# A change to a kernel

A Trainium2 kernel in raw Bass. Each change is traced through the code before it is run; then its result is given, and at the end why.

## The inputs

From the reference program:

~~~python
D_MODEL = 1024
BATCH = 1
SEQ = 512
DEPTH = 2
N_HEADS = 16
HEAD_DIM = D_MODEL // N_HEADS
D_FF = -(-8 * D_MODEL // (3 * 256)) * 256
N_A_LAYERS = DEPTH // 2
N_B_LAYERS = DEPTH - N_A_LAYERS
BLOCK = 128
ROPE_THETA = 10000.0
NORM_EPS = 1e-6
DILATED_BRANCHES = ((128, 1), (512, 4), (2048, 16))
DEPTH_2 = 1
HG_HEADS = 4
HG_KDIM = 128
HG_VDIM = 128
HG_KWIDTH = HG_HEADS * HG_KDIM
HG_WIDTH = HG_HEADS * HG_VDIM
DA_HEADS = 4
DA_HEAD_DIM = 64
DA_WIDTH = DA_HEADS * 2 * DA_HEAD_DIM
MIX_WIDTH = HG_WIDTH + DA_WIDTH
IN_SIZES = (HG_KWIDTH, HG_KWIDTH, HG_WIDTH, HG_WIDTH, DA_WIDTH, DA_WIDTH, DA_WIDTH)
IN_WIDTH = sum(IN_SIZES)
D_FF_2 = -(-8 * D_MODEL // (3 * 256)) * 256
CHUNK = 64
Q_BLOCK = 128
EPS = 1e-6
N_MOD = 6
_drawn_inputs = setup_inputs
def setup_inputs(seed=0):
    out = dict(first_inputs(seed))
    for name, value in second_inputs(seed + 1).items():
        if name != "x":
            out[name + "_2"] = value
    return out
def setup_inputs(seed=0):
    import zlib
    import numpy as np
    out = dict(_drawn_inputs(seed))
    spreads = {}
    factors = {'norm_mix': 3.272,
     'norm_kv': 8.0,
     'norm_ffn': 2.922,
     'norm_final': 2.708,
     'b_ada_2': 4.443,
     'norm1_w_2': 7.539,
     'hgrn_gnorm_w_2': 8.0,
     'diff_lambda_k1_2': 4.634,
     'diff_lambda_q2_2': 64.0,
     'diff_lambda_k2_2': 64.0,
     'diff_subln_w_2': 64.0,
     'norm2_w_2': 8.0,
     'final_norm_w_2': 7.678}
    for name, (base, spread) in spreads.items():
        noise = np.random.default_rng([zlib.crc32(name.encode()), seed]).standard_normal(out[name].shape)
        drawn = base * np.exp(spread * noise) if base else spread * noise
        out[name] = __import__('jax').numpy.asarray(drawn.astype(out[name].dtype))
    for name, factor in factors.items():
        out[name] = (out[name] * factor).astype(out[name].dtype)
    return out
~~~

## The kernel

This version passes the check below. Parts that the changes do not touch are left out, as marked.

~~~python
from contextlib import ExitStack
import concourse.bass as bass
import numpy as np
from concourse import mybir
P = 128
S = 512
D = 1024
KT = D // P
NB = S // P
F = 2816
FT = F // P
PAIRS = 8
HG = 4
# ... lines 14 to 51 left out
        self.sem, self.base = sem, base
def wait(eng, signal, value):
    if isinstance(value, int) and value <= 0:
        return
    if isinstance(signal, Since):
        eng.wait_ge(signal.sem, value + signal.base)
    else:
        eng.wait_ge(signal, value)
class Units:
    def __init__(self, weights, count, body, ring, before, used, widths=None):
# ... lines 62 to 78 left out
def build(nc, a, out):
    ctx = ExitStack()
    with ctx:
# ... lines 82 to 90 left out
        def sem(name):
            return ctx.enter_context(nc.semaphore(name))
# ... lines 93 to 120 left out
        token_sum, token_var, token_log, token_root, token_rstd = (small[:, 34 + 4 * n:38 + 4 * n] for n in range(5))
        spread = [wada[:, :], tmps[:, 0:2].rearrange("p a b -> p (a b)"), tmps[:, 2:4].rearrange("p a b -> p (a b)")]
# ... lines 123 to 196 left out
        xin = layout(region)("xin", [P, NB, D], F32)
        ps = ctx.enter_context(nc.psum_tensor("ps", [P, 8, S], F32))
# ... lines 199 to 204 left out
        before, used = 0, [0] * 4
        for name, count, body, ring in (("qkv", 8, 3, 3), ("o_a", 2, 4, 4), ("gu0", 11, 4, 4), ("down0", 4, 6, 3),
# ... lines 207 to 218 left out
        U = {u.name: u for u in phases}
# ... lines 220 to 224 left out
        def load_units(sp, at1):
            for u in phases:
# ... lines 227 to 251 left out
                            swap_halves(sp, at1, t - 1, 0)
                    continue
                if u.first == 0 or u.name == "o_b":
                    for j in range(u.body):
                        if u.first == 0 and j == 1:
                            for b in (1, 3):
                                sp.wait_ge(x_in[b], 16)
                        if u.name == "o_b" and j == 1:
                            swap_halves(sp, at1, PAIRS - 2, 1)
                        if u.name == "o_b" and j == 3:
                            for i in range(2):
                                swap_halves(sp, at1, PAIRS - 1, i)
                            sp.wait_ge(at1.peaked, 2 * PAIRS)
                            sp.wait_ge(at1.cosined, 2 * PAIRS)
                        one(0, j)
                    start = 1
                with sp.Fori(start, u.count) as t:
                    for j in range(u.body):
                        one(t, j)
        def ahead(u, t, j, end):
            if end and u.last and j + 2 >= u.body:
                return None
            return (t, j + 2) if j + 2 < u.body else (t + 1, j + 2 - u.body)
        def split_hi(act, u, pos, freed=2):
            if pos is None:
                return
            t, j = pos
            s, n = u.slot(j), u.widths[j] * P
            act.wait_ge(landed[s], u.landings(t, j))
            wait(act, mm_done, u.number(t, j) - freed)
            act.activation(whi[:, s, 0:n], raw[:, s, 0:n], ACT.Copy).then_inc(hi_done, 1)
        def split_lo(eng, u, pos, in_turn=False):
            if pos is None:
                return
            t, j = pos
            s, n = u.slot(j), u.widths[j] * P
            eng.wait_ge(hi_done, u.number(t, j) + 1)
            if in_turn:
                eng.wait_ge(lo_done, u.number(t, j))
            eng.tensor_tensor(wlo[:, s, 0:n], raw[:, s, 0:n], whi[:, s, 0:n].bitcast(F32),
                              ALU.subtract).then_inc(lo_done, 1)
        def product(pe, u, t, j, bank, hi, lo, k0=0, start=True, stop=True, ready=None, midway=None, part=None,
                    late=None, read=None):
            pe.wait_ge(lo_done, u.number(t, j) + 1)
            s, n = u.slot(j), u.widths[j]
            for k in range(n) if part is None else part:
                w = slice(k * P, (k + 1) * P)
                if k == 5 and midway is not None:
                    midway()
                if k == n - 1 and late is not None:
                    late()
                if callable(ready):
                    ready(k0 + k)
                elif ready is not None:
                    wait(pe, ready, k0 + k + 1)
                pe.matmul(ps[:, bank], whi[:, s, w], hi[:, k0 + k], start=start and k == 0, stop=False)
                pe.matmul(ps[:, bank], whi[:, s, w], lo[:, k0 + k], start=False, stop=False)
                mm = pe.matmul(ps[:, bank], wlo[:, s, w], hi[:, k0 + k], start=False,
                               stop=stop and k == n - 1)
                if read is not None and k < n - 1:
                    mm.then_inc(read, 1)
            if k == n - 1:
                mm.then_inc(mm_done, 1)
        def hold(eng, signal, value):
            wait(eng, signal, value)
            if not isinstance(value, int):
                eng.sem_inc(held[eng], 1)
        def column(name, k, n=1):
            at = VEC[name][0]
            return vec[:, bass.ds(k + at, n)] if not isinstance(k, int) else vec[:, at + k:at + k + n]
        const_in = sem("const_in")
        stick_in = sem("stick_in")
        short = sem("short")
# ... lines 325 to 330 stand in the diff
        f_ready, f_turned, f_moved = sem("f_ready"), sem("f_turned"), sem("f_moved")
        f_late, f_early = sem("f_late"), sem("f_early")
        f_sum, f_rstd, f_root = Since(e_total, 3), Since(e_rstd, 10 + NB), Since(e_root, 4)
        class Residual:
            sems = [sem(f"r_{n}") for n in ("h_new", "x_hi", "x_lo", "squared", "added", "total", "root", "rstd")]
            counts = [0] * 8
            def __init__(self, summed=True, scaled=True, alone=True, added=KT):
                (self.h_new,
                 self.x_hi,
                 self.x_lo,
                 self.squared,
                 self.added,
                 self.total,
                 self.root,
                 self.rstd,
                 ) = (Since(s, n) for s, n in zip(Residual.sems, Residual.counts))
                more = (KT * summed, KT * scaled, KT * scaled, KT * alone, (added + 1) * alone, 1 * alone, 2, 4)
                Residual.counts = [n + m for n, m in zip(Residual.counts, more)]
        r0a, r0f = Residual(), Residual()
        r1a, r1f = Residual(), Residual(alone=False)
        r2a, r2f = Residual(added=KT - 1), Residual(scaled=False)
        def residual_hi(act, r, m, gain):
            if not isinstance(m, int) or m >= 2:
                wait(act, r.added, m)
            hold(act, r.h_new, m + 1)
            if gain is None:
                return
            act.activation(xh[:, m], h[:, m], ACT.Copy, scale=column(gain, m)).then_inc(r.x_hi.sem, 1)
        def raw_hi(act, r, m, scale):
            act.activation(xh[:, m], h[:, m], ACT.Copy, scale=scale[:, bass.ds(m, 1)]).then_inc(r.x_hi.sem, 1)
        def raw_lo(dve, r, m, scale):
            wait(dve, r.x_hi, m + 1)
            dve.scalar_tensor_tensor(xl[:, m], h[:, m], scale[:, bass.ds(m, 1)], xh[:, m].bitcast(F32),
                                     ALU.mult, ALU.subtract).then_inc(r.x_lo.sem, 1)
        def shift_high(act, n):
            act.wait_ge(ada_out, (1, 4)[n])
            act.activation(shifts[n][:, :, 0], mod[:, 24 * n:24 * n + KT], ACT.Copy).then_inc(shift_hi, 1)
        def shift_low(dve, n):
            dve.wait_ge(shift_hi, n + 1)
            dve.tensor_tensor(shifts[n][:, :, 1], mod[:, 24 * n:24 * n + KT], shifts[n][:, :, 0].bitcast(F32),
                              ALU.subtract).then_inc(shift_lo, 1)
        def shift_products(pe, u, n, bank):
            pe.wait_ge(shift_lo, n + 1)
            for j in range(2):
                pe.wait_ge(lo_done, u.number(0, j) + 1)
                for k in range(KT):
                    w = slice(k * P, (k + 1) * P)
                    for part in (whi, wlo):
                        mm = pe.matmul(ps[:, bank, 2 * j:2 * j + 2], part[:, u.slot(j), w], shifts[n][:, k, :],
                                       start=k == 0 and part is whi, stop=k == KT - 1 and part is wlo, skip_group_check=True)
                mm.then_inc(biased, 1)
        def biases(dve, n, bank, sign):
            dve.wait_ge(biased, 2 * n + 2)
            dve.tensor_copy(bias_parts, ps[:, bank, 0:4]).then_inc(bias_step, 1)
            dve.wait_ge(bias_step, 3 * n + 1)
            dve.tensor_scalar(bias[:, 0:1], bias_parts[:, 0:1], bias_parts[:, 1:2], sign, ALU.add, ALU.mult)\
               .then_inc(bias_step, 1)
            dve.tensor_scalar(bias[:, 1:2], bias_parts[:, 2:3], bias_parts[:, 3:4], 1.0, ALU.add, ALU.mult)\
               .then_inc(bias_step, 1)
        def residual_sq(act, r, m, par):
            act.activation(sq[par][:, :], h[:, m], ACT.Square).then_inc(r.squared.sem, 1)
        def residual_lo(dve, r, m, gain):
            if gain is None:
                return
            wait(dve, r.x_hi, m + 1)
            dve.scalar_tensor_tensor(xl[:, m], h[:, m], column(gain, m), xh[:, m].bitcast(F32),
                                     ALU.mult, ALU.subtract).then_inc(r.x_lo.sem, 1)
        def pool_squares(pool, r, prior, ada=None, tiles=KT):
            def load_ada(start, stop):
                for n in range(24 * ada + start, 24 * ada + min(stop, 24)):
                    wait(pool, ada_sum, n - 1)
                    pool.dma_start(ada_w[n % 2], a["ada"][n, :, :]).then_inc(ada_in[n % 2], 16)
# ... lines 403 to 408 left out
            for m in range(tiles):
# ... lines 410 to 413 left out
                pool.tensor_tensor(sqsum[:, :], sqsum[:, :], sq[m % 2][:, :], ALU.add).then_inc(r.added.sem, 1)
        def twin_squares_pool(pool):
# ... lines 416 to 421 left out
            for m in range(KT):
                load_ada(3 * m + 2, 3 * m + 5)
                if 1 <= m < KT - 1:
# ... lines 425 to 427 left out
                    for sums, latest in (plain, gained):
                        pool.tensor_tensor(sums, sums, latest, ALU.add).then_inc(twin_added, 1)
# ... lines 430 to 437 left out
        def refine(dve, r, bank, dst=None):
            refine_var(dve, r, bank)
            refine_rest(dve, r, dst)
        def refine_var(dve, r, bank):
            wait(dve, r.total, 1)
            dve.tensor_scalar(var[:, :], ps[:, bank], 1.0 / D, EPS, ALU.mult, ALU.add).then_inc(r.rstd.sem, 1)
        def refine_rest(dve, r, dst=None, guess=None):
# ... lines 445 to 453 left out
            dve.scalar_tensor_tensor(dst[:, :], var[:, :], 1.5, guess[:, :], ALU.add, ALU.mult)\
# ... lines 455 to 581 left out
        def res_act(act, u, r, gain, rooted=True, begun=0, ada=None, raw=None, extra=None, sooner=False):
            per = 1 if u.body == 4 else 3
            def body(t, end=False):
                for j in range(u.body):
                    if begun == 2 and sooner and leading(t):
                        if j % 2 == 0:
                            split_hi(act, u, (1, j // 2), freed=3)
                    elif not leading(t) or j >= begun:
                        split_hi(act, u, ahead(u, t, j, end))
# ... lines 591 to 613 left out
        def res_dve(dve, u, r, gain, modulation=None, ada=None, regain=None, refined=True, put_off=False, begun=0, banks=EARLY,
                    raw=None, extra=None, sooner=False):
            per = 1 if u.body == 4 else 3
            def body(t, end=False):
                for j in range(u.body):
                    if begun == 2 and sooner and leading(t):
                        if j % 2 == 0:
                            split_lo(dve, u, (1, j // 2))
                    elif not leading(t) or j >= begun:
                        split_lo(dve, u, ahead(u, t, j, end))
# ... lines 624 to 628 left out
                    if j % per == per - 1:
# ... lines 630 to 634 left out
                        if modulation is None:
                            dve.tensor_tensor(h[:, m], ps[:, bank], h[:, m], ALU.add).then_inc(r.h_new.sem, 1)
                        else:
                            dve.scalar_tensor_tensor(h[:, m], ps[:, bank], mod[:, bass.ds(m + modulation, 1)],
                                                     h[:, m], ALU.mult, ALU.add).then_inc(r.h_new.sem, 1)
# ... lines 640 to 704 left out
        def ffn_act(act, u, f, raw=False):
            def body(t):
                for j in range(4):
                    early = raw and leading(t) and j < 2
                    if not early:
                        split_hi(act, u, ahead(u, t, j, False))
# ... lines 711 to 725 left out
        def ffn_dve(dve, u, f, scaled=True, raw=False):
            def body(t):
                for j in range(4):
                    early = raw and leading(t) and j < 2
                    if not early:
                        split_lo(dve, u, ahead(u, t, j, False))
                    if j % 2:
# ... lines 733 to 745 left out
                        if early:
                            dve.scalar_tensor_tensor(tmp[2 + i][:, :], tmp[2 + i][:, :], bias[:, 1:2], tmp[i][:, :],
                                                     ALU.add, ALU.mult).then_inc(f.prod.sem, 1)
# ... lines 749 to 794 left out
        def ada_product(dve, half, t, j):
# ... lines 796 to 798 left out
            dve.tensor_tensor(w[:, 0:4 * P], w[:, 0:4 * P], w[:, 4 * P:8 * P], ALU.add).then_inc(ada_half, 1)
            dve.wait_ge(ada_half, t * 12 + (2 * (24 * half + j) + 1))
            dve.tensor_tensor(w[:, 0:2 * P], w[:, 0:2 * P], w[:, 2 * P:4 * P], ALU.add).then_inc(ada_half, 1)
            dve.wait_ge(ada_half, t * 12 + (2 * (24 * half + j) + 2))
            wait(dve, ada_done, n - 1)
            dve.tensor_tensor(ada_part[par], w[:, 0:P], w[:, P:2 * P], ALU.add).then_inc(ada_sum, 1)
# ... lines 805 to 808 left out
        def ada_evac(dve, half):
            dve.wait_ge(ada_done, 24 * (half + 1))
            dve.tensor_tensor(mod[:, 24 * half:24 * half + 24], ps[:, 4, 0:24], column("b_ada", 24 * half, 24),
                              ALU.add).then_inc(ada_out, 1)
# ... lines 813 to 819 left out
        def setup_dve(dve):
# ... lines 821 to 833 left out
            step(dve.tensor_scalar(neglam, work[:, 4:5], -0.2, None, ALU.add))
            dve.wait_ge(set_a, 2)
            step(dve.tensor_tensor(work[:, 24:28], work[:, 16:20], work[:, 20:24], ALU.add))
            step(dve.reciprocal(work[:, 8:12], work[:, 24:28]))
            step(dve.tensor_tensor(lbound, work[:, 16:20], work[:, 8:12], ALU.mult))
            step(dve.tensor_scalar(gap, lbound, 1.0, -1.0, ALU.mult, ALU.add))
            step(dve.tensor_scalar(subln8, column("subln", 0), 0.8, None, ALU.mult))
        def twin_squares_act(act, u, r, raw):
            def body(t, end=False):
                for j in range(u.body):
                    split_hi(act, u, ahead(u, t, j, end))
                    if end and j == u.body - 1:
                        split_hi(act, U["duo"], (0, 2), freed=8)
                    ada_scale(act, 1, t, j)
                    if j % 3 == 2:
# ... lines 849 to 853 left out
                        act.activation(plain[not first], h[:, m], ACT.Square).then_inc(twin_squared, 1)
                        act.activation(gained[not first], h[:, m], ACT.Square, scale=column("final1", m)).then_inc(twin_squared, 1)
# ... lines 856 to 863 left out
        def twin_dve(dve, r):
            wait(dve, twin_total, 1)
            dve.tensor_scalar(var[:, :], ps[:, 7], EPS / D, EPS * EPS, ALU.mult, ALU.add).then_inc(twin_var.sem, 1)
            wait(dve, twin_total, 2)
            wait(dve, twin_var, 1)
            dve.scalar_tensor_tensor(twin[:, :], ps[:, 6], 1.0 / D, var[:, :], ALU.mult, ALU.add).then_inc(twin_var.sem, 1)
            split_lo(dve, U["duo"], (0, 3))
# ... lines 871 to 876 left out
            dve.scalar_tensor_tensor(twin[:, :], twin[:, :], 1.5, tmp[4][:, :], ALU.add, ALU.mult).then_inc(twin_var.sem, 1)
# ... lines 878 to 887 left out
        def lower_dve(dve, key, shift, m, tmp):
            dve.wait_ge(n_hi[key], m + 1)
            dve.scalar_tensor_tensor(xl[:, m], tmp[m % 2][:, :], mod[:, shift + m:shift + m + 1],
                                     xh[:, m].bitcast(F32), ALU.add, ALU.subtract).then_inc(n_lo[key], 1)
# ... lines 892 to 936 left out
        def soft_act(act, s, vtk, pr):
            def a_(t):
                for i in range(2):
# ... lines 940 to 945 left out
                    for b in range(NB):
                        w = (NB - b) * P
                        at = 4 * i + b
                        act.activation(pr[i][:, OFF[b]:OFF[b] + w], pr[i][:, OFF[b]:OFF[b] + w], ACT.Exp,
                                       bias=negpeak[:, at:at + 1], accum_out=mass[:, at:at + 1])\
# ... lines 951 to 956 left out
        def soft_dve(dve, s, table, pr):
            def peaks(t, i):
                for b, there in ((0, 1), (1, 5), (3, None), (2, 7)):
# ... lines 960 to 963 left out
                    dve.tensor_tensor_reduce(pr[i][:, OFF[b]:OFF[b] + w], tri_ps[i][:, OFF[b]:OFF[b] + w],
                                             table[:, S - w:S], 1.0, -3.0e38, ALU.add, ALU.max,
# ... lines 966 to 972 left out
                    dve.reciprocal(share[:, 4 * i:4 * i + 4], mass[:, 4 * i:4 * i + 4]).then_inc(s.shared, 1)
                    dve.wait_ge(s.shared, 2 * t + (i + 1))
                    for b in range(NB):
                        w = slice(OFF[b], OFF[b] + (NB - b) * P)
                        dve.tensor_scalar(pr[i][:, w], pr[i][:, w], share[:, 4 * i + b:4 * i + b + 1], None,
                                          ALU.mult).then_inc(s.scaled, 1)
            return peaks, shares
        def halves(x, half):
            y = x.rearrange("p (a w) -> p a w", w=2 * half)
            return y[:, :, 0:half], y[:, :, half:2 * half]
        def woven(eng, stage_g, stage_ag, stage_b, count):
            stage_g(0)
            stage_ag(0, 1)
            stage_b(0)
            with eng.Fori(1, count - 1) as i:
                stage_ag(i, i + 1)
                stage_b(i)
            stage_ag(count - 1, None)
            stage_b(count - 1)
        block = ctx.enter_context(nc.Block())
        @block.sync
        def _(sp):
            for b in range(0, NB, 2):
                sp.dma_start(xin[:, b, :], a["x"][0, b * P:(b + 1) * P, :]).then_inc(x_in[b], 16)
            load_units(sp, at1)
            for b in range(NB):
                sp.wait_ge(f_early, b + 1)
                sp.wait_ge(f_late, b + 1)
                sp.dma_start(out[0, b * P:(b + 1) * P, :], rows[:, b, :]).then_inc(out_in, 16)
            sp.wait_ge(out_in, 16 * NB)
        @block.gpsimd
        def _(pool):
            pool.memset(ones[:, :], 1.0).then_inc(filled, 1)
            pool_squares(pool, r0a, None)
            pool_squares(pool, r0f, r0a, ada=0)
            pool.wait_ge(mm_done, U["qkvb"].first)
            for buffer, name in ((sine[:, :], "sine"), (cosine, "cosine"), (dilated, "dilated")):
                pool.dma_start(buffer, a[name]).then_inc(at1.loaded, 16)
            pool.wait_ge(at1.loaded, 48)
            pool_squares(pool, r1a, r0f)
            twin_squares_pool(pool)
            u = U["duo"]
            wait(pool, twin_total, 2)
            staged = levels[:, 6:8, :].rearrange("p a b -> p (a b)")
            pool.dma_start(restart[:, :], a["restart"]).then_inc(tables_in, 16)
            pool.dma_start(staged, a["levmask"]).then_inc(tables_in, 16)
            for t in range(2):
                pool.dma_start(alibi[t][:, :], a["alibi"][:, t, :]).then_inc(alibi_in[t], 16)
            pool.wait_ge(tables_in, 32)
            pool.tensor_copy(levmask[:, :, :].rearrange("p a b -> p (a b)"), staged).then_inc(masks_in, 1)
            pool.wait_ge(ada_sum, 48)
            pool.memset(amat[:, :, :], 0.0).then_inc(cleared, 1)
            for t in range(HG):
                pool.wait_ge(duo_out, UNIT_OF["q", t] + 1)
                pool.wait_ge(rc.exp, 9 * t + 1)
                wait(pool, rc.cross, t)
                pool.tensor_tensor(qch, hq[:, :], elog_d, ALU.mult).then_inc(rc.qch, 1)
                for kind in "vd":
                    split_lo(pool, u, ahead(u, 0, UNIT_OF[kind, t], False), in_turn=True)
                if 1 <= t < HG - 1:
                    pool.wait_ge(df.masked, 8 * t)
                    pool.dma_start(alibi[(t + 1) % 2][:, :], a["alibi"][:, t + 1, :]).then_inc(alibi_in[(t + 1) % 2], 16)
            pool.wait_ge(rc.scan, HG)
            pool_squares(pool, r2a, None, tiles=KT - 1)
            pool_squares(pool, r2f, r2a, tiles=KT - 1)
        @block.scalar
        def _(act):
            gains = VEC["mix0"][1]
            act.dma_start(vec[:, 0:gains], a["vectors"][:, 0:gains]).then_inc(const_in, 16)
            act.dma_start(ident[:, :], a["ident"]).then_inc(const_in, 16)
            for b in range(1, NB, 2):
                act.dma_start(xin[:, b, :], a["x"][0, b * P:(b + 1) * P, :]).then_inc(x_in[b], 16)
            act.dma_start(vec[:, gains:NVEC], a["vectors"][:, gains:NVEC]).then_inc(vec_in, 16)
# ... lines 1046 to 1068 stand in the diff
                    act.wait_ge(e_root, 1)
                    act.activation(token_root, token_log, ACT.Exp, scale=-0.5).then_inc(e_root, 1)
            for m in range(2, KT):
                entry_copy(m)
            act.wait_ge(vec_in, 16)
            act.wait_ge(filled, 1)
            setup_act(act)
            u = U["qkv"]
            def stage_ag(t, following):
                soft_plus(t, 0)
                act.wait_ge(v_turned, t + 1)
                wait(act, pv_done, t)
                act.activation(vtok[:, :, :].rearrange("p a b -> p (a b)"), ps[:, 7], ACT.Copy)\
                   .then_inc(v_tok, 1)
                soft_plus(t, 1)
                for i in range(2):
                    act.wait_ge(stay_done, 6 * t + 3 * (i + 1))
                    act.activation(stay_hi[i], stay[i][:, :], ACT.Copy).then_inc(stay_cut, 1)
                for j in range(3):
                    following_hi(following, j)
                if following is None:
                    split_hi(act, U["o_a"], (0, 2))
            def soft_plus(t, i):
                n = 2 * t + (i + 1)
                if i == 0:
                    act.wait_ge(z_done, n)
                    act.activation(elog[0][:, :], tri_ps[0], ACT.Abs).then_inc(z_abs, 1)
                    act.wait_ge(z_abs, t + 1)
                    act.activation(elog[0][:, :], elog[0][:, :], ACT.Exp, scale=-1.0).then_inc(z_exp, 1)
                else:
                    act.wait_ge(z_neg, 2 * t + 2)
                    act.activation(elog[1][:, :], elog[1][:, :], ACT.Exp).then_inc(z_exp, 1)
                act.wait_ge(z_exp, n)
                act.activation(elog[i][:, :], elog[i][:, :], ACT.Ln, bias=1.0).then_inc(z_log, 1)
            def following_hi(t, j):
                if t is not None:
                    split_hi(act, u, ahead(u, t, j, False))
            def stage_g(t):
                for j in range(3):
                    split_hi(act, u, ahead(u, t, j, False))
            def stage_b(t):
                for i in range(2):
                    act.wait_ge(cum_done, 2 * t + (i + 1))
                    act.activation(wexp[i][:, :], tri_ps[i], ACT.Exp).then_inc(w_done, 1)
                hold(act, pv_done, t + 1)
                act.activation(oh[:, t], ps[:, 0 if closing(t) else 7], ACT.Copy).then_inc(o_hi, 1)
            woven(act, stage_g, stage_ag, stage_b, PAIRS)
            res_act(act, U["o_a"], r0a, "ffn0", begun=1)
            act.activation(csil, column("c", 0, KT), ACT.Silu).then_inc(set_a, 1)
            ffn_act(act, U["gu0"], f0)
            act.preload_act_table_set(EXP_LN)
            act.wait_ge(set_a, 3)
            res_act(act, U["down0"], r0f, "mix1", rooted=False, ada=0)
            act.wait_ge(mm_done, U["qkvb"].first)
            for m in range(KT):
                act.activation(yh[:, m], h[:, m], ACT.Copy, scale=column("kv", m)).then_inc(y_hi, 1)
                if m == 4:
                    root(act, r0f)
                    split_hi(act, U["qkvb"], (0, 2))
            u = U["qkvb"]
            def rope_hi(t):
                for j in range(3):
                    if not leading(t) or j:
                        split_hi(act, u, ahead(u, t, j, False))
                if leading(t):
                    act.wait_ge(at1.out, 2)
                    for part in (2, 3):
                        there, here = 32 * part, 32 * (part ^ 1)
                        act.dma_start(crossed[1][there:there + 32, :], tmp[1][here:here + 32, :]).then_inc(first_swap, 16)
            def output_hi(s, t):
                flat_act(act, s, probt, t)
                hold(act, s.pv, t + 1)
                act.activation(oh[:, t], ps[:, 0 if closing(t) else 7], ACT.Copy).then_inc(s.hi, 1)
            soften = soft_act(act, at1, vtok1, prob)
            def soft_a(t):
                soften(t)
                if closing(t):
                    split_hi(act, U["o_b"], (0, 2))
# ... lines 1147 to 1153 left out
            split_hi(act, U["duo"], (0, 3), freed=3)
# ... lines 1155 to 1164 left out
            def high(kind, t):
                split_hi(act, u, ahead(u, 0, UNIT_OF[kind, t], False))
# ... lines 1167 to 1170 left out
            def head_square(m, bank):
                act.wait_ge(valued, m + 1)
                wait(act, hn.lo, m)
                act.activation(onew, ps[:, bank], ACT.Square).then_inc(hn.squared, 1)
# ... lines 1175 to 1209 left out
            def weights_of(t, i):
                act.wait_ge(df.peaked, 2 * t + (2 - i))
                for b in range(NB):
                    w = slice(OFF[b], OFF[b] + (NB - b) * P)
                    at = 4 * i + b
                    act.activation(dprob[i][:, w], dprob[i][:, w], ACT.Exp, bias=negpeak[:, at:at + 1],
                                   accum_out=mass[:, at:at + 1]).then_inc(df.exped, 1)
            for t in range(-1, HG):
# ... lines 1218 to 1276 left out
                elif t >= 0:
                    split_hi(act, U["mix"], (0, 2))
                    split_hi(act, U["mix"], (0, 3), freed=3)
                if t >= 0:
                    head_root(2 * t)
                if more:
                    decays(n, 2)
                    if n:
                        wait(act, turned, 2 * n)
                        unit_out("i", n, ACT.Copy, hv)
                    decays(n, 3)
                if n == 0:
                    act.activation(oraw[:, :], var[:, :], ACT.Ln).then_inc(r1f.root.sem, 1)
                    wait(act, r1f.root, 1)
                    act.activation(oraw[:, :], oraw[:, :], ACT.Exp, scale=-0.5).then_inc(r1f.root.sem, 1)
                    shift_high(act, 1)
                if t >= 0 and more:
                    high("g", n)
                if more:
                    act.preload_act_table_set(SILU)
                    wait(act, hn.scaled, 2 * n - 3)
                    unit_out("g", n, ACT.Silu, hgate[n % 2][:, :])
                    token_out(2 * n, 4, vtok2)
                if t >= 0:
                    act.wait_ge(df.flipped, t + 1)
                    act.activation(dprob[1][:, :], tri_ps[0], ACT.Copy).then_inc(df.flat, 1)
                if more:
                    act.preload_act_table_set(EXP_LN)
                if t >= 0:
                    head_hi(2 * t, t)
                if more:
                    decays(n, 4)
                    decays(n, 5)
                    high("v", n)
                    act.wait_ge(turned, 2 * n + 1)
                    unit_out("v", n, ACT.Copy, hv)
                    decays(n, 6)
                    decays(n, 7)
                if t >= 0:
                    head_square(2 * t + 1, 3)
                if more:
                    high("d", n)
                    wait(act, df.scored, 8 * n)
                    unit_out("d", n, ACT.Copy, qd[:, :], scale=0.125)
                    token_out(2 * n + 1, 5, vtok3)
            head_root(2 * HG - 1)
            head_hi(2 * HG - 1, 2 * HG - 1)
            res_act(act, U["mix"], r2a, None, begun=2, rooted=False, raw=scale2, sooner=True,
                    extra=lambda: split_hi(act, U["gu2"], (0, 2), freed=3))
            split_hi(act, U["gu2"], (0, 3), freed=3)
            root(act, r2a)
            modulate_act(act, "2", 24, (tmp[0], tmp[1]), U["gu2"])
            ffn_act(act, U["gu2"], f2, raw=True)
            act.preload_act_table_set(EXP_LN)
            u = U["down2"]
            for n in range(u.count * u.body):
                t, j = n // u.body, n % u.body
                split_hi(act, u, ahead(u, t, j, t == u.count - 1))
                if j % 3 == 2:
                    m = n // 3
                    if m >= 2:
                        wait(act, r2f.added, m)
                    wait(act, r2f.h_new, m + 1)
                    residual_sq(act, r2f, m, m % 2)
                    act.activation(gain_h[:, m], h[:, m], ACT.Copy, scale=column("final2", m)).then_inc(f_ready, 1)
                    if m == 4:
                        act.wait_ge(f_turned, 4)
                        for b in range(NB):
                            act.activation(rows[:, b, 0:S], ps[:, 2 + b], ACT.Copy).then_inc(f_moved, 1)
            wait(act, f_rstd, 1)
            act.activation(last_log, last_var, ACT.Ln).then_inc(f_root.sem, 1)
            wait(act, f_root, 1)
            act.activation(last_root, last_log, ACT.Exp, scale=-0.5).then_inc(f_root.sem, 1)
            wait(act, f_rstd, 4)
            act.wait_ge(f_moved, NB)
            for b in range(NB):
# ... lines 1353 to 1368 stand in the diff
            dve.wait_ge(e_rstd, 2)
            dve.scalar_tensor_tensor(token_var, token_var, -0.5, token_root, ALU.mult, ALU.mult).then_inc(e_rstd, 1)
            dve.wait_ge(e_rstd, 3)
            dve.scalar_tensor_tensor(token_rstd, token_var, 1.5, token_root, ALU.add, ALU.mult).then_inc(e_rstd, 1)
            dve.wait_ge(e_rstd, 4)
            for b in range(NB):
                dve.tensor_scalar(diagonal[:, b * P:(b + 1) * P], ident[:, :], token_rstd[:, b:b + 1], None, ALU.mult)\
                   .then_inc(e_rstd, 1)
            dve.wait_ge(stick_in, 32)
            dve.tensor_copy(identb[:, :], ident[:, :]).then_inc(short, 1)
            dve.tensor_copy(causalb[:, :], causal[:, :]).then_inc(short, 1)
            dve.tensor_copy(negtri[:, :], tri[:, :]).then_inc(short, 1)
            dve.tensor_scalar(negones[:, :], ones[:, :], -1.0, None, ALU.mult).then_inc(short, 1)
            dve.scalar_tensor_tensor(negabove[:, :], ones[:, :], -1.0, tri[:, :], ALU.mult, ALU.subtract).then_inc(short, 1)
            dve.wait_ge(e_total, 1)
            dve.tensor_copy(rstd[:, :], ps[:, 7]).then_inc(e_rstd, 1)
            dve.wait_ge(vec_in, 16)
            setup_dve(dve)
            dve.wait_ge(e_rstd, 5 + NB)
            u = U["qkv"]
            def stage_ag(t, following):
                dve.wait_ge(z_done, 2 * t + 2)
                dve.tensor_scalar(stay[1][:, :], tri_ps[1], 0.0, None, ALU.max).then_inc(z_neg, 1)
                dve.wait_ge(z_neg, 2 * t + 1)
                dve.scalar_tensor_tensor(elog[1][:, :], stay[1][:, :], -2.0, tri_ps[1], ALU.mult, ALU.add).then_inc(z_neg, 1)
                for i in range(2):
                    dve.wait_ge(z_log, 2 * t + (i + 1))
                    if i == 0:
                        dve.scalar_tensor_tensor(stay[0][:, :], tri_ps[0], 0.0, elog[0][:, :], ALU.max, ALU.add)\
                           .then_inc(stay_done, 1)
                    else:
                        dve.tensor_tensor(stay[1][:, :], stay[1][:, :], elog[1][:, :], ALU.add).then_inc(stay_done, 1)
                    for b in (2, 1):
                        n = S - (b + 1) * P
                        own, behind = OFF[b] + P, OFF[b + 1]
                        dve.wait_ge(stay_done, 6 * t + (3 * i + 3 - b))
                        dve.tensor_tensor(stay[i][:, own:own + n], stay[i][:, own:own + n], stay[i][:, behind:behind + n],
                                          ALU.add).then_inc(stay_done, 1)
                    if i == 0 and following is not None:
                        evacuate(following, 0)
                for i in range(2):
                    dve.wait_ge(stay_cut, 2 * t + (i + 1))
                    dve.tensor_tensor(stay_lo[i], stay[i][:, :], stay_hi[i].bitcast(F32), ALU.subtract)\
                       .then_inc(stay_rest, 1)
                if following is not None:
                    split_lo(dve, u, ahead(u, following, 0, False))
                    evacuate(following, 1)
                    split_lo(dve, u, ahead(u, following, 1, False))
                    split_lo(dve, u, ahead(u, following, 2, False))
                    evacuate(following, 2)
                else:
                    split_lo(dve, U["o_a"], (0, 2))
            def stage_g(t):
                for j in range(3):
                    split_lo(dve, u, ahead(u, t, j, False))
                    evacuate(t, j)
            def evacuate(t, j):
                dve.wait_ge(mm_done, u.number(t, j) + 1)
                if j == 0:
                    wait(dve, v_turned, t)
                    dve.tensor_tensor(vT[:, :], ps[:, 6], rstd[:, :], ALU.mult).then_inc(qkv_out, 1)
                elif j == 1:
                    wait(dve, z_done, 2 * t)
                    dve.scalar_tensor_tensor(qT[:, :], ps[:, 7], 0.125, rstd[:, :], ALU.mult, ALU.mult)\
                       .then_inc(qkv_out, 1)
                else:
                    dve.tensor_tensor(kT[:, :], ps[:, 6], rstd[:, :], ALU.mult).then_inc(qkv_out, 1)
            def stage_b(t):
                dve.wait_ge(o_hi, t + 1)
                dve.tensor_tensor(ol[:, t], ps[:, 0 if closing(t) else 7], oh[:, t].bitcast(F32), ALU.subtract)\
                   .then_inc(o_lo, 1)
            woven(dve, stage_g, stage_ag, stage_b, PAIRS)
# ... lines 1441 to 1457 left out
            def turn(t, i, dst):
# ... lines 1459 to 1466 left out
                dve.tensor_tensor(dst[:, :], dst[:, :], tmp[3 + i][:, :], ALU.add).then_inc(at1.roped, 1)
            def rope_g(t):
                if not leading(t):
                    split_lo(dve, u, ahead(u, t, 0, False))
# ... lines 1471 to 1474 left out
                if leading(t):
                    split_lo(dve, u, ahead(u, t, 0, False))
# ... lines 1477 to 1483 left out
                split_lo(dve, u, ahead(u, t, 1, False))
# ... lines 1485 to 1491 left out
                if not leading(t):
                    split_lo(dve, u, ahead(u, t, 2, False))
# ... lines 1494 to 1497 left out
                if leading(t):
                    split_lo(dve, u, ahead(u, t, 2, False))
            peaks, shares = soft_dve(dve, at1, dilated, prob)
            def soft_a(t):
# ... lines 1502 to 1504 left out
                if closing(t):
                    split_lo(dve, U["o_b"], (0, 2))
# ... lines 1507 to 1514 left out
            dve.scalar_tensor_tensor(scale1, mod[:, 8:16], 1.0, column("norm1", 0, KT), ALU.add, ALU.mult)\
# ... lines 1516 to 1521 left out
            res_dve(dve, U["down1"], r1f, None, ada=1, refined=False, raw=scale1, extra=lambda: split_lo(dve, u, (0, 2)))
# ... lines 1523 to 1527 left out
            def stage_norm():
# ... lines 1529 to 1531 left out
                dve.scalar_tensor_tensor(scale2, mod[:, 32:40], 1.0, column("norm2", 0, KT), ALU.add, ALU.mult)\
# ... lines 1533 to 1537 left out
            def low(kind, t):
                split_lo(dve, u, ahead(u, 0, UNIT_OF[kind, t], False), in_turn=kind == "f")
            def head_var(m, bank):
                dve.wait_ge(hn.total, m + 1)
                dve.tensor_scalar(var[:, :], ps[:, bank], 1.0 / P, EPS, ALU.mult, ALU.add).then_inc(hn.steps, 1)
            def head_rest(m):
# ... lines 1544 to 1549 left out
                dve.scalar_tensor_tensor(var[:, :], var[:, :], 1.5, droot, ALU.add, ALU.mult).then_inc(hn.steps, 1)
# ... lines 1551 to 1583 left out
            def gate_first(t):
                dve.wait_ge(duo_out, UNIT_OF["f", t] + 1)
                dve.tensor_scalar(cum, cum, 1.0, 3.0e38, ALU.add, ALU.min).then_inc(rc.gate, 1)
            def gate_rest(t):
# ... lines 1588 to 1591 left out
                dve.scalar_tensor_tensor(cum, cum, -2.0, elog_d, ALU.add, ALU.mult).then_inc(rc.gate, 1)
                dve.wait_ge(rc.gate, 4 * t + 3)
                dve.tensor_scalar(cum, cum, gap[:, t:t + 1], lbound[:, t:t + 1], ALU.mult, ALU.add).then_inc(rc.gate, 1)
            def scan(t):
# ... lines 1596 to 1598 left out
                dve.tensor_tensor_scan(cum, restart[:, :], elog_d, 0.0, ALU.mult, ALU.add).then_inc(rc.scan, 1)
# ... lines 1600 to 1630 left out
            def peaks(t, i):
# ... lines 1632 to 1636 left out
                for b, there in ((0, 1), (1, 5), (3, None), (2, 7)):
# ... lines 1638 to 1641 left out
                    dve.tensor_tensor_reduce(dprob[i][:, OFF[b]:OFF[b] + w], tri_ps[i][:, OFF[b]:OFF[b] + w],
                                             alibi[t % 2][:, S - w:S], 1.0, -3.0e38, ALU.add, ALU.max,
# ... lines 1644 to 1657 left out
            def mix_shares(t):
# ... lines 1659 to 1661 left out
                for b in range(NB):
                    w = slice(OFF[b], OFF[b] + (NB - b) * P)
                    dve.wait_ge(df.scaled, 4 * t + (b + 1))
                    dve.scalar_tensor_tensor(dprob[0][:, w], dprob[0][:, w], share[:, b:b + 1], dprob[1][:, w],
                                             ALU.mult, ALU.add).then_inc(df.mixed, 1)
            for t in range(-1, HG):
# ... lines 1668 to 1686 left out
                if t >= 0:
                    split_lo(dve, u, ahead(u, 0, UNIT_OF["k", t], False), in_turn=not more)
# ... lines 1689 to 1710 left out
                elif t >= 0:
                    mix_shares(t)
                    head_var(2 * t, 3)
                    split_lo(dve, U["mix"], (0, 2), in_turn=True)
                    split_lo(dve, U["mix"], (0, 3))
# ... lines 1716 to 1745 left out
            res_dve(dve, U["mix"], r2a, None, modulation=16, regain="final1", begun=2, banks=EARLY_MIX, refined=False,
                    raw=scale2, sooner=True, extra=lambda: split_lo(dve, U["gu2"], (0, 2)))
            refine_var(dve, r2a, 7)
            split_lo(dve, U["gu2"], (0, 3))
# ... lines 1750 to 1757 left out
            dve.tensor_scalar(last_var, ps[:, 6, 0:NB], 1.0 / D, EPS, ALU.mult, ALU.add).then_inc(f_rstd.sem, 1)
# ... lines 1759 to 1764 left out
            dve.scalar_tensor_tensor(last_rstd, last_var, 1.5, last_root, ALU.add, ALU.mult).then_inc(f_rstd.sem, 1)
# ... lines 1766 to 1770 left out
        def _(pe):
            pe.wait_ge(const_in, 32)
            pe.wait_ge(filled, 1)
            for b in range(NB):
                pe.wait_ge(x_in[b], 16)
                for m in range(KT):
                    mm = pe.transpose(ps[:, entry_bank(m), b * P:(b + 1) * P], xin[:, b, m * P:(m + 1) * P], ident[:, :])
                    if b == NB - 1:
                        mm.then_inc(in_t, 1)
            u = U["qkv"]
            def stage_g(t, part=(0, 1, 2)):
                for j in part:
# ... lines 1783 to 1793 left out
                    product(pe, u, t, j, 6 + j % 2, xh, xl, ready=e_lo if first else None)
# ... lines 1795 to 2149 left out
def kernel(**inputs):
# ... lines 2151 to 2154 left out
    qkv, kv, w_in, W = i["w_qkv_a"][0], i["w_kv"], i["w_in_2"][0], HG * P
    arrays = {
        "x": i["x"],
        "vectors": vectors(i),
        "qkv": interleave(tiles(qkv[:, 2 * D:]), tiles(qkv[:, :D]), tiles(qkv[:, D:2 * D])),
# ... lines 2160 to 2183 left out
~~~

## The check

Each version is built for the chip and then run in the instruction-level simulator with its race detector on. The run must end, and the outputs must be finite and agree with the reference within bounds. A version can fail by a data race, a semaphore race, a deadlock, NaN or inf, wrong values, a read of memory that it has not written, or a refusal by the build. The simulator fills memory that was never written with NaN and refuses most reads of bytes that still belong to an earlier tile. The race detector takes semaphore waits and drains, with what follows from them, as order. Queue order serves between TensorE's matmuls and transposes, except in the row-tile case below; on another engine it does not order a compute instruction's write after an earlier compute instruction's read, whatever the distance. It also counts as data races, when nothing orders them, two engines on one PSUM bank and 32-partition quadrant, reads included; two matmuls from different row tiles of one tiling mode into one bank and quadrant; and two Pool instructions in which different Q7 cores both read or both write the same 16 partitions, the cores being counted from each operand's start partition. A wait on an engine's compute instruction covers its earlier compute instructions. Most reads of SBUF or PSUM bytes last written under another tensor's name are refused, padding included.

## Change 1, to the kernel above

~~~diff
--- before.py
+++ after.py
@@ -325,6 +325,7 @@
         x_in = [sem(f"x_in{b}") for b in range(NB)]
         vec_in = sem("vec_in")
         e_squared, e_root, e_rstd, e_total = sem("e_squared"), sem("e_root"), sem("e_rstd"), sem("e_total")
+        late_squared = sem("late_squared")
         e_hi, e_lo, e_copied = sem("e_hi"), sem("e_lo"), sem("e_copied")
         in_t = sem("in_t")
         out_in = sem("out_in")
@@ -1046,23 +1047,21 @@
             act.dma_start(causal[:, :], a["causal"]).then_inc(stick_in, 16)
             act.dma_start(tri[:, :], a["negtri"]).then_inc(stick_in, 16)
             act.preload_act_table_set(EXP_LN)
-            for b in range(NB):
+            for b in range(2):
                 act.wait_ge(x_in[b], 16)
-                if b == 3:
-                    act.wait_ge(e_squared, 1)
-                act.activation(spread[b % 3], xin[:, b, :], ACT.Square, accum_out=token_sum[:, b:b + 1])\
+                act.activation(spread[b], xin[:, b, :], ACT.Square, accum_out=token_sum[:, b:b + 1])\
                    .then_inc(e_squared, 1)
             act.wait_ge(const_in, 32)
+            split_hi(act, U["qkv"], (0, 0))
             def entry_copy(m):
-                act.wait_ge(e_lo, m + 1)
                 act.activation(h[:, m], ps[:, entry_bank(m)], ACT.Copy).then_inc(e_copied, 1)
             for m in range(KT):
                 act.wait_ge(in_t, m + 1)
                 act.activation(xh[:, m], ps[:, entry_bank(m)], ACT.Copy, scale=column("mix0", m)).then_inc(e_hi, 1)
-                if m in (0, 4):
-                    split_hi(act, U["qkv"], (0, m // 4))
-                if m in (2, 3):
-                    entry_copy(m - 2)
+                if m == 4:
+                    split_hi(act, U["qkv"], (0, 1))
+                if m in (0, 3):
+                    entry_copy(m // 3)
                 if m == 5:
                     act.wait_ge(e_rstd, 1)
                     act.activation(token_log, token_var, ACT.Ln).then_inc(e_root, 1)
@@ -1353,16 +1352,23 @@
                 act.activation(rows[:, b, 0:S], rows[:, b, 0:S], ACT.Copy, scale=last_rstd[:, b:b + 1]).then_inc(f_early, 1)
         @block.vector
         def _(dve):
+            for b in (2, 3):
+                dve.wait_ge(x_in[b], 16)
+                wait(dve, late_squared, b - 2)
+                dve.tensor_tensor_reduce(spread[2], xin[:, b, :], xin[:, b, :], 1.0, 0.0, ALU.mult, ALU.add,
+                                         token_sum[:, b:b + 1]).then_inc(late_squared, 1)
             dve.wait_ge(const_in, 32)
             dve.wait_ge(filled, 1)
-            dve.wait_ge(e_squared, NB)
+            dve.wait_ge(e_squared, 2)
+            dve.wait_ge(late_squared, 2)
             dve.tensor_scalar(token_var, token_sum, 1.0 / D, EPS, ALU.mult, ALU.add).then_inc(e_rstd, 1)
+            split_lo(dve, U["qkv"], (0, 0))
             for m in range(KT):
                 dve.wait_ge(e_hi, m + 1)
                 dve.scalar_tensor_tensor(xl[:, m], ps[:, entry_bank(m)], column("mix0", m), xh[:, m].bitcast(F32),
                                          ALU.mult, ALU.subtract).then_inc(e_lo, 1)
-                if m in (0, 4):
-                    split_lo(dve, U["qkv"], (0, m // 4))
+                if m == 4:
+                    split_lo(dve, U["qkv"], (0, 1))
             dve.wait_ge(e_root, 2)
             dve.wait_ge(e_rstd, 1)
             dve.tensor_tensor(token_var, token_var, token_root, ALU.mult).then_inc(e_rstd, 1)
~~~

### Trace

1. The diff, hunk by hunk.
 - Hunk 1: one new semaphore, `late_squared`, initially 0.
 - Hunk 2a (ACT): the squaring loop shrinks from b = 0..3 to b = 0..1, writes `spread[0]` and `spread[1]` plus `token_sum` columns 0 and 1, and loses `act.wait_ge(e_squared, 1)`.
 - Hunk 2b (ACT): `split_hi(act, U["qkv"], (0, 0))` moves ahead of the m loop; it touches `raw`, `whi`, `landed`, `hi_done`.
 - Hunk 2c (ACT): `entry_copy(m)` loses `act.wait_ge(e_lo, m + 1)`; it reads PSUM bank `entry_bank(m)` and writes `h[:, m]`.
 - Hunk 2d (ACT): the second `split_hi` stays at m = 4; `entry_copy(0)` moves from m = 2 to m = 0, and `entry_copy(1)` stays at m = 3.
 - Hunk 3a (DVE): b = 2, 3 are squared by `tensor_tensor_reduce` into `spread[2]`, with accumulation into `token_sum` columns 2 and 3.
 - Hunk 3b (DVE): the wait on `e_squared` becomes 2, with a wait for `late_squared` at 2.
 - Hunk 3c (DVE): `split_lo(dve, U["qkv"], (0, 0))` moves ahead of the m loop.

2. Hunk 3a, by trips. For b = 2 the wait is `dve.wait_ge(x_in[2], 16)`, and `wait(dve, late_squared, 0)` returns at once because of `value <= 0`. The instruction writes `spread[2]` and `token_sum[:, 2:3]`, and `late_squared` becomes 1. For b = 3, `x_in[3]` at 16 and `late_squared` at 1 are waited for, so the second write of `spread[2]` follows completion of the first. Does the operand order match? The printed softmax call passes out, in0, in1, scale, initial value, op0, op1, accumulator, and the new call has 1.0, 0.0, `ALU.mult`, `ALU.add` in those places. The result is the sum of x·x, as Square with `accum_out` gave. Shapes are [128, 1024] for `xin[:, b, :]` and 2 × 512 = 1024 for `spread[2]`. Both inputs are the same SBUF tensor, starting at the same partition, so the quadrant hazard does not arise.

3. Do ACT and DVE share bytes in the squares? ACT uses `wada` and `tmps[:, 0:2]`; DVE uses `tmps[:, 2:4]`. The token_sum columns are 0, 1 against 2, 3. These are disjoint. With only two trips, ACT uses two different buffers, so the removed `e_squared` wait guarded a reuse (`spread[3 % 3]`) that no longer exists.

4. Is `token_sum` complete before it is read? `dve.wait_ge(e_squared, 2)` covers columns 0 and 1, and `dve.wait_ge(late_squared, 2)` covers 2 and 3. Each column has been written under the name `small` before `token_var` is computed. A same-engine read after write on DVE does need such a wait, and it is there.

5. Deadlock around the early split? ACT waits for `const_in` at 32, then in `split_hi` for `landed[s]`, with `wait(act, mm_done, 0 - 2)` returning at once. It increments `hi_done` to 1. DVE issues the `token_var` instruction (e_rstd = 1) before `split_lo`, which waits for `hi_done` at 1. ACT needs `e_rstd` at 1 only at m = 5. The weight DMA is issued by sync: in the first phase it waits for `x_in[1]` and `x_in[3]` only at j == 1, after unit 0, and those DMAs precede everything on ACT. No cycle appears. The second pair keeps its place: `split_hi` (0, 1) at m = 4 raises `hi_done` to 2, and DVE waits for 2 after its own m = 4 trip.

6. Could `whi` or `wlo` of unit 0 lie over `xin`, now that they are written before `in_t` reaches 1? The layout of the region is left out, so this is not decided here.

7. Hunk 2c. ACT at m = 0:
 `act.wait_ge(in_t, 1)`;
 `act.activation(xh[:, 0], ps[:, entry_bank(0)], ...).then_inc(e_hi, 1)`, giving e_hi = 1;
 then `entry_copy(0)`: `act.activation(h[:, 0], ps[:, entry_bank(0)], ACT.Copy)` with no wait.
 DVE at m = 0: `dve.wait_ge(e_hi, 1)`, then `scalar_tensor_tensor(xl[:, 0], ps[:, entry_bank(0)], ...)`.
 Both instructions read all 128 partitions and 512 fp32 columns of one bank, hence all four quadrants.

8. Is there an order between those two reads? DVE's only link to ACT is `e_hi` at 1, which completes before `entry_copy(0)` is issued; a wait covers earlier instructions, not the following one. For the opposite order, ACT would need a wait on `e_lo` or on something DVE signals after its read. Between ACT's xh[0] and the copy there is none. DVE has no wait on `e_copied` before its read, since at m = 0 the printed loop waits for `e_hi` alone. Nothing orders the pair, and in practice DVE is released exactly when ACT begins the copy.

9. Does a read against a read matter? The Trainium skill's "PSUM — Partial Sum Buffer" says that ScalarE and VectorE in the same bank and quadrant at once raise PSUM_COLLISION, a read paired with a read among them, and that colliding readers mostly get wrong data. The check counts the same pair as a data race. So it is a fault even though neither access writes PSUM.

10. A middle trip and the last. At m = 3, ACT has set e_hi to 4 and issues `entry_copy(1)`; DVE's read of `entry_bank(1)` needs e_hi at 2 and nothing signals its end to ACT. At m = 5, ACT waits for `e_rstd` at 1, but that increment belongs to `token_var`, before every DVE read of the entry banks, so it orders none of them. After the loop, `entry_copy(2)` to `entry_copy(7)` have no wait between them, and `vec_in` and `filled` come only later. For `entry_copy(7)`, DVE waits for e_hi at 8 and may still be reading `entry_bank(7)`. All eight copies are unordered against DVE's read of the same index. In the earlier version `act.wait_ge(e_lo, m + 1)` put each copy after that DVE read.

11. Are the values themselves otherwise right? `h[:, m]` is still copied from the finished transposes, since `in_t` at m + 1 precedes each copy. PE has stopped writing bank m by then, assuming distinct `entry_bank` values for the eight m; that helper is left out. PE's later waits before reusing the banks are also left out and are not needed for the finding.

12. Weighing. The square split, its accumulation and the early weight split close through `late_squared`, `e_squared` and `hi_done`. The removed `e_lo` wait leaves ACT and DVE reading one bank and quadrant without order, first at m = 0 and then at every m. This holds on every schedule, because no semaphore joins the two reads. The forecast is a data race by PSUM bank conflict, met at `entry_copy(0)` against the first `xl` instruction.

Verdict before the run: it fails with a data race (chance of passing: 4 in 100).

### Result

The version failed with a data race.

~~~text
PsumBankConflict: PSUM bank conflict (core 0): DVE READ(ps) and the earlier Activation READ(ps) both use PSUM bank 6, partitions 0-31, and nothing orders them: the earlier instruction is Activation instruction #12 and engine DVE is only synchronized with Activation instructions through #11.
Prior Instruction I-1126 : ACT Activation out=[dt.float32@h_49_set:[[4096, 128], [1, 512]]] in=[dt.float32@ps_set+3072:[[4096, 128], [1, 512]], 0, 1, 0] func=ActivationFunctionType.Copy  update:S[e_copied]++1
Current Instruction I-3165 : DVE TensorScalarPtr wait:S[e_hi]>=1 out=[dt.float32r@xl_51_set:[[4096, 128], [1, 512]]] in=[dt.float32@ps_set+3072:[[4096, 128], [1, 512]], dt.float32@vec_55_set:[[394, 128], [1, 1]], dt.float32@xh_50_set:[[4096, 128], [1, 512]]] op0=AluOpType.mult reverse0=False op1=AluOpType.subtract reverse1=False apply_transpose=False is_tensor_scalar_addr=False is_scalar_tensor_tensor=True is_tensor_tensor_scan=False negate_second_output=False  update:S[e_lo]++1
~~~

## Trying a fix

Steps 7 to 10 found this fault: the Activation READ I-1126 of bank 6 is `entry_copy(0)`, instruction #12, and I-3165 is the first `xl` read, synchronized only through #11. Restoring the `e_lo` wait inside `entry_copy` orders all eight copies.

~~~diff
--- before.py
+++ after.py
@@ -1055,4 +1055,5 @@
             split_hi(act, U["qkv"], (0, 0))
             def entry_copy(m):
+                act.wait_ge(e_lo, m + 1)
                 act.activation(h[:, m], ps[:, entry_bank(m)], ACT.Copy).then_inc(e_copied, 1)
             for m in range(KT):
~~~

Each copy now follows the DVE read of the same bank. At m = 0 ACT waits for `e_lo` at 1, which DVE reaches from `e_hi` at 1 and `hi_done` at 1, both raised earlier, so no cycle forms; at m = 3 `e_lo` at 2 is likewise reachable. The moved squares and early split stay. The remaining risk is an overlay or a guard in lines left out, such as a later use of `tmps`. Chance of passing: 88 in 100.

The patched version passed the check.

The run confirms that the restored `e_lo` wait orders the copies; the patched version was not run on a chip. The patch cures the fault and keeps the moved squares and early split. At m = 0 ACT now waits for DVE's `xl[:, 0]` before it can start `xh[:, 1]`. The forecast's overlay risk did not show, but no hunk was tested alone.

## Why change 1 failed

Two engines may not be on one PSUM bank and quadrant without order, reads included: the check's statement and the Trainium skill's "PSUM — Partial Sum Buffer" both give it. Before the change, the wait in `entry_copy` protected these reads.

The fault is real on a chip whenever the reads overlap: the skill page measured ScalarE-read with VectorE-read raising the error, mostly with wrong data. The kernel was not run on a chip.

The trace in hindsight. The forecast of the trace was right. Steps 8 and 9 decided it.

Step 2, "The printed softmax call passes ... op1, accumulator": the printed call stops at `ALU.max,`; its accumulator argument is left out, so that part was inferred. Step 5, "those DMAs precede everything on ACT": the DMAs for `vec` and `ident` are issued before them, which leaves the absence of a cycle unchanged. Step 8, "DVE's only link to ACT is `e_hi` at 1": DVE has also waited for `e_squared` at 2 and `hi_done` at 1, but ACT instructions before the copy raise both, so the copy stays uncovered. That `e_hi` "completes before `entry_copy(0)` is issued", and that DVE is released "exactly when ACT begins the copy", are claims of timing that no printed line supports; the finding needs only that the wait does not cover the copy and that no wait on ACT orders the copy after DVE's read.

Steps 6 and 11 rested on the left-out region layout and `entry_bank`. The patched version keeps the square split and the early weight split, so the passed check found no fault in the parts that steps 2 to 6 examine.

To carry over. When a wait is dropped from a PSUM access on one engine, check whether another engine reads or writes the same bank and quadrant, even if both only read, and whether a remaining wait still orders one access after the other, in either direction. A wait for the instruction before an access does not cover the access itself.
